# A change to a kernel

A Trainium2 kernel in raw Bass. Each change is traced through the code before it is run; then its result is given, and at the end why.

## The inputs

From the reference program:

~~~python
D_MODEL = 2048
BATCH = 1
SEQ = 256
DEPTH = 1
CHUNK = 64
HEAD_DIM = 64
SWA_HEADS = (D_MODEL // 2) // HEAD_DIM
SWA_KV_HEADS = 2
SWA_GROUP = SWA_HEADS // SWA_KV_HEADS
WINDOW = 128
WINDOW_CHUNKS = WINDOW // CHUNK
BAND = WINDOW_CHUNKS * CHUNK
SB_HEADS = (D_MODEL // 2) // HEAD_DIM
SB_BLOCK = 128
NUM_BUCKETS = 32
MAX_DISTANCE = 128
W_QA = SWA_HEADS * HEAD_DIM
W_KVA = SWA_KV_HEADS * HEAD_DIM
W_SB = SB_HEADS * HEAD_DIM
MIX_WIDTH = W_QA + W_SB
IN_WIDTH = W_QA + 2 * W_KVA + 3 * W_SB
SPLITS = (W_QA, W_QA + W_KVA, W_QA + 2 * W_KVA, W_QA + 2 * W_KVA + W_SB, W_QA + 2 * W_KVA + 2 * W_SB)
D_FF = -(-8 * D_MODEL // (3 * 256)) * 256
N_MOD = 6
EPS = 1e-6
kernel_name = "hybrid_swa_sink_stickbreak_adaln_block"
_drawn_inputs = setup_inputs
def setup_inputs(seed: int = 0) -> dict:
    key = jax.random.key(seed)
    ks = jax.random.split(key, 20)
    f32 = jnp.float32
    nrm = lambda k, shape, s: jax.random.normal(k, shape, f32) * s
    return {
        "x": nrm(ks[0], (BATCH, SEQ, D_MODEL), 1.0),
        "c": nrm(ks[1], (BATCH, D_MODEL), 1.0),
        "w_ada": nrm(ks[2], (DEPTH, D_MODEL, N_MOD * D_MODEL), 0.5 * D_MODEL ** -0.5),
        "b_ada": nrm(ks[3], (DEPTH, N_MOD * D_MODEL), 0.01),
        "g_mix": 1.0 + nrm(ks[4], (DEPTH, D_MODEL), 0.02),
        "w_in": nrm(ks[5], (DEPTH, D_MODEL, IN_WIDTH), D_MODEL ** -0.5),
        "b_in": nrm(ks[6], (DEPTH, IN_WIDTH), 0.02),
        "rel_bias": nrm(ks[7], (NUM_BUCKETS, SWA_HEADS), 0.5),
        "sinks": nrm(ks[8], (DEPTH, SWA_HEADS), 1.0),
        "g_out_a": 1.0 + nrm(ks[9], (DEPTH, W_QA), 0.02),
        "g_out_b": 1.0 + nrm(ks[10], (DEPTH, W_SB), 0.02),
        "w_o": nrm(ks[11], (DEPTH, MIX_WIDTH, D_MODEL), MIX_WIDTH ** -0.5),
        "b_o": nrm(ks[12], (DEPTH, D_MODEL), 0.02),
        "g_ffn": 1.0 + nrm(ks[13], (DEPTH, D_MODEL), 0.02),
        "w_gate": nrm(ks[14], (DEPTH, D_MODEL, D_FF), D_MODEL ** -0.5),
        "w_up": nrm(ks[15], (DEPTH, D_MODEL, D_FF), D_MODEL ** -0.5),
        "w_down": nrm(ks[16], (DEPTH, D_FF, D_MODEL), D_FF ** -0.5),
        "g_final": 1.0 + nrm(ks[17], (D_MODEL,), 0.02),
    }
def setup_inputs(seed=0):
    import zlib
    import numpy as np
    out = dict(_drawn_inputs(seed))
    spreads = {}
    factors = {'b_ada': 3.798,
     'g_mix': 8.0,
     'b_in': 3.714,
     'sinks': 8.0,
     'g_out_a': 8.0,
     'g_out_b': 8.0,
     'b_o': 8.0,
     'g_ffn': 8.0,
     'g_final': 2.838}
    for name, (base, spread) in spreads.items():
        noise = np.random.default_rng([zlib.crc32(name.encode()), seed]).standard_normal(out[name].shape)
        drawn = base * np.exp(spread * noise) if base else spread * noise
        out[name] = __import__('jax').numpy.asarray(drawn.astype(out[name].dtype))
    for name, factor in factors.items():
        out[name] = (out[name] * factor).astype(out[name].dtype)
    return out
~~~

## The kernel

This version passes the check below. Parts that the changes do not touch are left out, as marked.

~~~python
from contextlib import ExitStack
import math
import numpy as np
import concourse.bass as bass
from concourse import mybir
F32 = mybir.dt.float32
F32R = mybir.dt.float32r
BF16 = mybir.dt.bfloat16
ALU = mybir.AluOpType
ACT = mybir.ActivationFunctionType
P = 128
D = 2048
TOK = 256
NBLK = TOK // P
KC = D // P
FF = 5632
FC = FF // P
HEADS = 16
DH = 64
EPS = 1e-6
VECS = 89
SCALE = DH ** -0.5
SOFTPLUS_MAX = 40.0
NEG = -1e30
BUCKETS, MAX_DISTANCE, CHUNK = 32, 128, 64
REL = 2 * P + P - 1
QA, KA, VA, QS, KS, VS = 0, 1024, 1152, 1280, 2304, 3328
N = 512
HALF = 1024
GROUPS_IN = [("kvA", KA, "kv", 4), ("qA0", QA, "T", 8), ("qA1", QA + N, "T", 8),
             ("kS0", KS, "T", 8), ("qS0", QS, "T", 8), ("vS0", VS, "N", 8),
             ("kS1", KS + N, "T", 8), ("qS1", QS + N, "T", 8), ("vS1", VS + N, "N", 8)]
FIRST = [sum(g[3] for g in GROUPS_IN[:i]) for i in range(len(GROUPS_IN) + 1)]
IN_SLOTS = FIRST[-1]
OUT_SLOTS = 2 * 4 * 4
MAIN = IN_SLOTS + OUT_SLOTS
RING = 4
AHEAD = 3
F_ITERS = FF // N
F_SLOTS = 16
DOWN_BASE = MAIN + F_ITERS * F_SLOTS
DOWN_SLOTS = FC // 2
ADA_RING1 = 8
ADA_RING = 2
ADA_ITERS = 8
Z = 3
START = [13 + 2 * n for n in range(16)] + [45 + 2 * n for n in range(8)] + [63, 65, 66, 68, 70, 71, 73, 75]
STEP2, STEP3 = 3, 5
def heads_at(slot, lag):
    return [n for n in range(2 * HEADS) if START[n] + lag == slot]
def group_at(slot):
    for g in range(len(GROUPS_IN)):
        if slot < FIRST[g + 1]:
            return g, slot - FIRST[g], GROUPS_IN[g][3]
    s = slot - IN_SLOTS
    return len(GROUPS_IN) + s // 4, s % 4, 4
T_JOBS = ([(21, "gate1", 0), (22, "gate1", 1), (37, "gate1", 2), (38, "gate1", 3), (53, "col", 6)]
# ... lines 58 to 60 left out
def t_jobs_after(slot):
    return [(i, kind, j) for i, (at, kind, j) in enumerate(T_JOBS) if at == slot]
def fills_until(kind, index):
    return T0 + next(i for i, job in enumerate(T_JOBS) if job[1:] == (kind, index)) + 1
OA_DONE_SLOT = 53
OB_DONE_SLOT = 82
BO_SLOT = 64
def build(nc, x, c, w_ada, b_ada, g_mix, w_in, b_in, rel_bias, sinks, g_out_a, g_out_b, w_o, b_o,
          g_ffn, w_gate, w_up, w_down, g_final, ident_c, flip_c, tri_c, causal_c, band_c, onehot_c, out):
    x_d = x.rearrange("b (t p) d -> p (b t) d", p=P)
    out_d = out.rearrange("b (t p) d -> p (b t) d", p=P)
    w_ada, w_in, w_o, w_gate, w_up, w_down = (
        w.rearrange("l (k p) n -> p (l k) n", p=P) for w in (w_ada, w_in, w_o, w_gate, w_up, w_down))
    def over_partitions(row_ap, n):
        return row_ap.partition_broadcast(P)
    with ExitStack() as ctx:
        def sb(name, shape, dt=F32, stack=ctx):
            return stack.enter_context(nc.sbuf_tensor(name, shape, dt))
        def sem(name):
            return ctx.enter_context(nc.semaphore(name))
        resid = sb("resid", [P, NBLK, D])
# ... lines 82 to 84 left out
            gfin = sb("gfin", [P, D], F32, s)
            fin = sb("fin", [P, NBLK, D], F32, s)
# ... lines 87 to 95 left out
        acc = sb("acc", [P, 2, HALF])
        ada = sb("ada", [P, ADA_RING, HALF])
        stage = sb("stage", [P, 2, N])
        ident = sb("ident", [P, P])
# ... lines 100 to 102 left out
        c_act = sb("c_act", [P, KC])
# ... lines 104 to 106 left out
        ssq = sb("ssq", [P, 5, NBLK, 4])
        stat = sb("stat", [P, 30])
        with ExitStack() as a:
            with ExitStack() as s:
                ada1 = sb("ada1", [P, ADA_RING1, HALF], F32, s)
                flip = sb("flip", [P, P], F32, s)
                band = sb("band", [P, 2 * P], F32, s)
                band_bf = sb("band_bf", [P, 2 * P], BF16, s)
                onehot = sb("onehot", [BUCKETS, REL + 1], F32, s)
                rel_sb = sb("rel_sb", [BUCKETS, HEADS], F32, s)
# ... lines 117 to 142 left out
            tri = sb("tri", [P, P], F32, a)
            negones = sb("negones", [P, P], F32, a)
            causal_bf = sb("causal_bf", [P, P], BF16, a)
            ident_bf = sb("ident_bf", [P, P], BF16, a)
# ... lines 147 to 155 left out
        hid_hi = sb("hid_hi", [P, FC, TOK], F32R)
        hid_lo = sb("hid_lo", [P, FC, TOK], F32R)
        table_d = nc.dram_tensor("table_d", [HEADS, REL + 1], F32, kind="Internal")
        gemm = ctx.enter_context(nc.psum_tensor("gemm", [P, 4, N], F32))
        zb = ctx.enter_context(nc.psum_tensor("zb", [P, Z, N], F32))
        tb = ctx.enter_context(nc.psum_tensor("tb", [P, N], F32))
        const_in = sem("const_in")
        x_in = sem("x_in")
        vb_in = sem("vb_in")
        raw_in = [sem(f"raw_in{i}") for i in range(RING)]
        ada1_in = [sem(f"ada1_in{i}") for i in range(ADA_RING1)]
        ada_in = [sem(f"ada_in{i}") for i in range(ADA_RING)]
        hi_made = sem("hi_made")
# ... lines 169 to 173 left out
        acc_seed = sem("acc_seed")
        ada_used = sem("ada_used")
# ... lines 176 to 180 left out
        cast_made = sem("cast_made")
        cols_made = sem("cols_made")
        c_made = sem("c_made")
        ssq_made = sem("ssq_made")
# ... lines 185 to 187 left out
        diag_made = sem("diag_made")
# ... lines 189 to 213 left out
        up_free = sem("up_free")
        hid_high = sem("hid_high")
        stage_free = sem("stage_free")
        gate2_made = sem("gate2_made")
        gate2_kept = sem("gate2_kept")
        down_free = sem("down_free")
        gfin_in = sem("gfin_in")
        fin_made = sem("fin_made")
        stored = sem("stored")
        N_IN = len(GROUPS_IN)
        V_IN = [g for g, s in enumerate(GROUPS_IN) if s[2] == "N"]
        A_IN = [g for g, s in enumerate(GROUPS_IN) if s[2] == "T"]
        PAIRS_X, PAIRS_O = KC // 2, 4
        PART_A, PART_B, PART_2 = PAIRS_X, PAIRS_X + PAIRS_O, PAIRS_X + 2 * PAIRS_O
        ACT_MAIN = len(A_IN) + 1
        DVE_MAIN = len(V_IN) + 1 + 8
        def wait_banks(eng, g):
            if g < 2:
                return
            o = g - 2
            if o < N_IN and GROUPS_IN[o][2] != "N":
                eng.wait_ge(act_evicted, sum(1 for k in range(o + 1) if GROUPS_IN[k][2] != "N"))
            if o >= N_IN or GROUPS_IN[o][2] != "T":
                eng.wait_ge(dve_evicted, sum(1 for k in range(o + 1) if k >= N_IN or GROUPS_IN[k][2] != "T"))
        def banks(g):
            return 2 * (g % 2)
        block = ctx.enter_context(nc.Block())
        @block.sync
        def _(sp):
            for dst, src in ((ident[:], ident_c), (flip[:], flip_c), (tri[:], tri_c), (causal, causal_c),
                             (band[:], band_c), (onehot[:], onehot_c), (rel_sb[:], rel_bias)):
                sp.dma_start(dst, src).then_inc(const_in, 16)
            rows = lambda v: v.rearrange("l (r p) -> (l r) p", p=P)
            row = 0
            for src in (rows(c), rows(g_mix), rows(g_ffn), rows(g_out_a), rows(g_out_b),
                        rows(b_in[:, QS:QS + 1024]), rows(b_in[:, KS:KS + 1024]), rows(b_in[:, QA:QA + 1024]),
                        rows(b_in[:, KA:KA + P])):
                sp.dma_start(vecs[row:row + src.shape[0], :], src).then_inc(const_in, 16)
                row += src.shape[0]
            for b in range(NBLK):
                sp.dma_start(resid[:, b, :], x_d[:, b, :]).then_inc(x_in, 16)
            def load_first(k, q, kc):
                sp.dma_start(ada1[:, k % ADA_RING1, :], w_ada[:, kc, bass.ds(q * HALF, HALF)]
                             ).then_inc(ada1_in[k % ADA_RING1], 16)
            for k in range(ADA_RING1):
                load_first(k, 0, k)
            with sp.Fori(0, 3) as i:
                for k in range(KC):
                    sp.wait_ge(ada_used, i * KC + (k + 1))
                    load_first(k, i + (k + 8) // KC, (k + 8) % KC)
            for k in range(ADA_RING1):
                sp.wait_ge(ada_used, 3 * KC + k + 1)
                load_first(k, 3, k + 8)
            sp.dma_start(bvS[:], over_partitions(b_in[0, VS:VS + 1024], 1024)).then_inc(vb_in, 16)
# ... lines 268 to 286 left out
            def load_ada(k):
                q, kc = 4 + k // KC, k % KC
                if k >= ADA_RING:
                    sp.wait_ge(ada_used, 64 + k - ADA_RING + 1)
                sp.dma_start(ada[:, k % ADA_RING, :], w_ada[:, kc, q * HALF:(q + 1) * HALF]
                             ).then_inc(ada_in[k % ADA_RING], 16)
# ... lines 293 to 308 left out
            def gate_up(first, end, half):
                with sp.Fori(0, end - first) as i:
                    for k in range(F_SLOTS):
# ... lines 312 to 316 left out
                        if half is not None and k % 4 == 0:
                            j = k // 4
                            sp.wait_ge(ada_used, i * 4 + (160 + KC * half + j - ADA_RING + 1))
                            sp.dma_start(ada[:, j % ADA_RING, :],
                                         w_ada[:, bass.ds(i * 4 + j, 1), (10 + half) * HALF:(11 + half) * HALF]
                                         .rearrange("p k n -> p (k n)")).then_inc(ada_in[j % ADA_RING], 16)
            gate_up(0, 4, 0)
            gate_up(4, 8, 1)
            gate_up(8, F_ITERS, None)
            with sp.Fori(0, 2) as i:
                for s in range(2 * DOWN_SLOTS):
                    g, ss = divmod(s, DOWN_SLOTS)
                    sp.wait_ge(lo_made, i * (2 * DOWN_SLOTS) + (DOWN_BASE + s - RING + 1))
                    sp.dma_start(raw[:, s % RING, :].rearrange("p (k n) -> p k n", k=2),
                                 w_down[:, 2 * ss:2 * ss + 2, bass.ds(i * (2 * N) + g * N, N)]
                                 ).then_inc(raw_in[s % RING], 16)
            for b in range(NBLK):
                sp.wait_ge(fin_made, b + 1)
                sp.dma_start(out_d[:, b, :], fin[:, b, :]).then_inc(stored, 16)
            sp.wait_ge(stored, 16 * NBLK)
        @block.gpsimd
        def _(pool):
            nc.gpsimd.memset(ones[:], 1.0).then_inc(fills_made, 1)
            nc.gpsimd.memset(negones[:], -1.0).then_inc(fills_made, 1)
            for q in range(12):
                if 2 <= q < 6:
                    pool.wait_ge(tb_full, q)
                elif q >= 6:
                    pool.wait_ge(tb_full, fills_until(*{4: ("gate1", 1), 5: ("gate1", 3)}.get(q - 2, ("col", q - 2))))
                nc.gpsimd.memset(acc[:, q % 2, :], 0.0).then_inc(acc_clear, 1)
                pool.wait_ge(acc_clear, q + 1)
                pool.dma_start(acc[0:1, q % 2, :], b_ada[:, q * HALF:(q + 1) * HALF]).then_inc(acc_seed, 16)
                pool.wait_ge(acc_seed, 16 * (q + 1))
            pool.wait_ge(slot_used, DOWN_BASE)
            pool.dma_start(gfin[:], over_partitions(g_final, D)).then_inc(gfin_in, 16)
        @block.tensor
        def _(pe):
            mm, tr = nc.tensor.matmul, nc.tensor.transpose
            pe.wait_ge(const_in, 16 * 16)
            tr(tb[:, 0:VECS], vecs[0:VECS, :], ident[0:VECS, 0:VECS]).then_inc(tb_full, 1)
            mm(zb[0:HEADS, 0, 0:REL + 1], rel_sb[:], onehot[:], start=True, stop=True).then_inc(zb_full, 1)
            for j in range(PAIRS_X):
                if j == 0:
                    pe.wait_ge(diag_made, 2)
                    pe.wait_ge(x_in, 32)
                if j >= 2:
                    pe.wait_ge(zb_empty, j - 1)
# ... lines 364 to 369 left out
            pe.wait_ge(rows_in, 16)
            pe.wait_ge(cast_made, 3)
            for j in range(HEADS // 2):
                pe.wait_ge(zb_empty, PAIRS_X + j - 1)
# ... lines 374 to 377 left out
            def sum_cols(q):
                for n in range(8):
                    last = mm(tb[:, n:n + 1], acc[:, q % 2, n * P:(n + 1) * P], ones[:, 0:1],
                              start=True, stop=True, skip_group_check=True)
                return last
# ... lines 383 to 387 left out
            def tokens_out(g, r, kcs, first, last_kc, hi, lo, width=N, base=0, wbase=0, wstep=N):
                for j, kc in enumerate(kcs):
                    for b in range(NBLK):
                        o = gemm[:, banks(g) + b, 0:width] if width == N else gemm[:, banks(g) + 1, b * width:(b + 1) * width]
                        a_hi, a_lo = hi[:, kc, b * P:(b + 1) * P], lo[:, kc, b * P:(b + 1) * P]
                        h = w_hi[:, r, wbase + j * wstep:wbase + j * wstep + width]
                        l = w_lo[:, r, wbase + j * wstep:wbase + j * wstep + width]
                        st = first and j == 0 and (width == N or b == 0)
                        mm(o, a_hi, h, start=st, stop=False, skip_group_check=True)
                        mm(o, a_lo, h, start=False, stop=False, skip_group_check=True)
                        end = mm(o, a_hi, l, start=False, stop=(last_kc and j == len(kcs) - 1), skip_group_check=True)
                return end
            def columns_out(g, r, kcs, first, last_kc, hi, lo, ntiles=4, wstep=N):
                for j, kc in enumerate(kcs):
                    for n in range(ntiles):
                        o = gemm[:, banks(g) + n // 2, (n % 2) * TOK:(n % 2 + 1) * TOK]
                        h = w_hi[:, r, j * wstep + n * P:j * wstep + (n + 1) * P]
                        l = w_lo[:, r, j * wstep + n * P:j * wstep + (n + 1) * P]
                        st = first and j == 0 and n % 2 == 0
                        mm(o, h, hi[:, kc, :], start=st, stop=False, skip_group_check=True)
                        mm(o, h, lo[:, kc, :], start=False, stop=False, skip_group_check=True)
                        end = mm(o, l, hi[:, kc, :], start=False, stop=(last_kc and j == len(kcs) - 1), skip_group_check=True)
                return end
# ... lines 411 to 532 left out
            with pe.Fori(0, F_ITERS) as i:
                for k in range(F_SLOTS):
# ... lines 535 to 542 left out
                    columns_out(k // 8, k % RING, range(2 * s, 2 * s + 2), s == 0, s == 7, act_hi, act_lo
                                ).then_inc(slot_used, 1)
            pe.wait_ge(ada_used, 12 * KC)
            pe.wait_ge(zb_empty, 3 * PAIRS_X)
            pe.wait_ge(tb_empty, T0 + len(T_JOBS))
            for j in range(4):
                mm(zb[:, j, :] if j < Z else tb[:], ones[:], acc[:, j // 2, (j % 2) * N:(j % 2 + 1) * N],
                   start=True, stop=True).then_inc(gate2_made, 1)
            pe.wait_ge(stage_free, F_ITERS + 1)
            with pe.Fori(0, 2) as i:
                for s in range(2 * DOWN_SLOTS):
                    g, ss = divmod(s, DOWN_SLOTS)
                    if ss == 0:
                        pe.wait_ge(down_free, i * 2 + (g + 1))
                    pe.wait_ge(lo_made, i * (2 * DOWN_SLOTS) + (DOWN_BASE + s + 1))
                    tokens_out(g, s % RING, range(2 * ss, 2 * ss + 2), ss == 0, ss == DOWN_SLOTS - 1, hid_hi, hid_lo
                               ).then_inc(slot_used, 1)
        @block.scalar
        def _(act):
            A = nc.scalar.activation
            act.sem_inc(gate_free, 1)
            act.wait_ge(tb_full, 1)
            A(cols[:, 0:VECS], tb[:, 0:VECS], ACT.Copy).then_inc(cols_made, 1)
            act.wait_ge(cols_made, 1)
            act.sem_inc(tb_empty, 1)
            A(c_act[:], cols[:, 0:16], ACT.Silu).then_inc(c_made, 1)
            nc.scalar.preload_act_table_set("natural_log_exp_and_others")
            A(qbias[:, 0:8], cols[:, 64:72], ACT.Copy, scale=SCALE).then_inc(c_made, 1)
            A(qbias[:, 8:16], cols[:, 80:88], ACT.Copy, scale=SCALE).then_inc(c_made, 1)
            act.wait_ge(zb_full, 1)
            A(yT[0:HEADS, 0:2, :].rearrange("p a b -> p (a b)")[:, 0:REL + 1], zb[0:HEADS, 0, 0:REL + 1],
              ACT.Copy).then_inc(table_kept, 1)
            act.wait_ge(table_kept, 1)
            act.dma_start(table_d.ap(), yT[0:HEADS, 0:2, :].rearrange("p a b -> p (a b)")[:, 0:REL + 1]).then_inc(table_out, 16)
            act.wait_ge(table_out, 16)
            act.dma_start(table_rows[:], bass.AP(table_d, 0, [[1, P], [REL + 1, HEADS], [1, 2 * P]])).then_inc(rows_in, 16)
            def first_inv_rms(n):
                v, y = stat[:, 6 * n:6 * n + 2], stat[:, 6 * n + 2:6 * n + 4]
                act.wait_ge(mean_made, n + 1)
                A(y, v, ACT.Ln).then_inc(lns_made, 1)
                act.wait_ge(lns_made, n + 1)
                A(y, y, ACT.Exp, scale=-0.5).then_inc(inv_made, 1)
# ... lines 585 to 600 left out
            def split_pair(j, pair, src, scale, shift, hi, release=None):
                if j >= 2:
                    act.wait_ge(part_lo, j - 1)
                for cc in range(2):
                    k = 2 * pair + cc
                    A(stage[:, j % 2, cc * TOK:(cc + 1) * TOK], src(cc), ACT.Identity, scale=scale[:, k:k + 1],
                      bias=0.0 if shift is None else shift[:, k:k + 1]).then_inc(part_full, 1)
                act.wait_ge(part_full, 2 * j + 2)
                if release is not None:
                    act.sem_inc(release, 1)
                A(hi[:, 2 * pair:2 * pair + 2, :], stage[:, j % 2, :].rearrange("p (a b) -> p a b", a=2),
                  ACT.Copy).then_inc(part_hi, 1)
            def high(r, loaded, used):
                act.wait_ge(raw_in[r], loaded)
                if used is not None:
                    act.wait_ge(slot_used, used)
                A(w_hi[:, r, :], raw[:, r, :], ACT.Copy).then_inc(hi_made, 1)
# ... lines 618 to 622 left out
            def evict(g):
                kind = GROUPS_IN[g][2]
                name = GROUPS_IN[g][0]
                act.wait_ge(slot_used, FIRST[g + 1])
                if kind == "kv":
                    A(kA[0:DH, 0, :], gemm[0:DH, 0, 0:TOK], ACT.Identity, bias=cols[0:DH, 88:89])
                    A(kA[DH:P, 1, :], gemm[DH:P, 0, 0:TOK], ACT.Identity, bias=cols[DH:P, 88:89]).then_inc(act_evicted, 1)
                    return
                dst, first = {"qA0": (qA, 0), "qA1": (qA, 4), "kS0": (kS0, 0), "qS0": (qS0, 0),
                              "kS1": (kS1, 0), "qS1": (qS1, 0)}[name]
                for n in range(4):
                    src = gemm[:, banks(g) + n // 2, (n % 2) * TOK:(n % 2 + 1) * TOK]
                    col = 4 * int(name[-1]) + n
                    if name[0] == "q":
                        b = qbias[:, (8 if name[1] == "A" else 0) + col:(8 if name[1] == "A" else 0) + col + 1]
                        last = A(dst[:, first + n, :], src, ACT.Identity, bias=b, scale=SCALE)
                    else:
                        last = A(dst[:, first + n, :], src, ACT.Identity, bias=cols[:, 72 + col:73 + col])
                last.then_inc(act_evicted, 1)
            def softmax_exp(n):
                act.wait_ge(shifted, n + 1)
                pr = prob[:, n % Z, :]
                A(pr[:, 0:P], pr[:, 0:P], ACT.Exp, bias=negmax[:, n, 0:1], accum_out=den[:, n, 0:1])
                A(pr[:, P:3 * P], pr[:, P:3 * P], ACT.Exp, bias=negmax[:, n, 1:2],
                  accum_out=den[:, n, 1:2]).then_inc(exped, 1)
            def softplus(n):
                pr = prob[:, n % Z, :]
                act.wait_ge(shifted, n + 1)
                A(pr, pr, ACT.Exp).then_inc(exped, 1)
                act.wait_ge(exped, n + 1)
                A(pr, pr, ACT.Ln, bias=1.0).then_inc(logged, 1)
            def weights_out(n):
                act.wait_ge(second, n + 1)
                A(probT[:, n % Z, :], zb[:, n % Z, 0:3 * P], ACT.Copy if n < HEADS else ACT.Exp).then_inc(probs, 1)
            def t_take(i, kind, j):
                act.wait_ge(tb_full, T0 + i + 1)
                if kind == "gate1":
                    A(gate1[:, j * N:(j + 1) * N], tb[:], ACT.Copy).then_inc(tb_empty, 1)
                elif kind == "col":
                    A(mods[:, j // 2, (j % 2) * 8:(j % 2 + 1) * 8], tb[:, 0:8], ACT.Copy).then_inc(tb_empty, 1)
                else:
                    base, g0, hi = (PART_A, 48, oTa_hi) if kind == "oA" else (PART_B, 56, oTb_hi)
                    if kind == "oB" and j == 0:
                        act.wait_ge(slot_used, IN_SLOTS)
                    split_pair(base + j, j, lambda cc: tb[:, cc * TOK:(cc + 1) * TOK], cols[:, g0:g0 + 8], None, hi, tb_empty)
            sums = 2
            def squares(row, b, src, col=0, out=junk):
                nonlocal sums
                act.wait_ge(ssq_made, sums)
                sums += 1
                A(out[:, 0:src.shape[1]], src, ACT.Square,
                  accum_out=ssq[:, row, b, col:col + 1]).then_inc(ssq_made, 1)
# ... lines 675 to 709 left out
            with act.Fori(0, F_ITERS) as i:
                for k in range(F_SLOTS):
                    t = MAIN + k + AHEAD
                    high(t % RING, i * (4 * F_SLOTS) + 16 * (t // RING + 1), i * F_SLOTS + (t - RING + 1))
                    if k == 7:
                        act.wait_ge(slot_used, i * F_SLOTS + (MAIN + 8))
                        act.wait_ge(stage_free, i + 1)
                        A(stage[:], gemm[:, 0:2, :], ACT.Silu).then_inc(gate_free, 1)
                act.wait_ge(up_free, i + 2)
                A(hid_hi[:, bass.ds(i * 4, 4), :], stage[:].rearrange("p a (b t) -> p (a b) t", b=2),
                  ACT.Copy).then_inc(hid_high, 1)
            for j in range(4):
                act.wait_ge(gate2_made, 4)
# ... lines 723 to 726 left out
                    t = DOWN_BASE + k + AHEAD
                    high(t % RING, i * 16 + 16 * (t // RING + 1), i * RING + (t - RING + 1))
            nc.scalar.preload_act_table_set("natural_log_exp_and_others")
            t = DOWN_BASE + 4 * DOWN_SLOTS - 1
            high(t % RING, 16 * (t // RING + 1), t - RING + 1)
            for b in range(NBLK):
                act.wait_ge(down_free, 2 + 3)
                squares(4, b, resid[:, b, 0:3 * N], 0, square_out[:])
            for b in range(NBLK):
                act.wait_ge(down_free, 2 + 4)
                squares(4, b, resid[:, b, 3 * N:4 * N], 1, square_out[:])
            first_inv_rms(4)
        @block.vector
        def _(dve):
            V = nc.vector
            links = 0
            norms = 0
            def link(ins):
                nonlocal links
                links += 1
                ins.then_inc(chained, 1)
                dve.wait_ge(chained, links)
            def inv_rms(s, sums, width):
                nonlocal norms
                norms += 1
                v, y, t = (stat[:, s + 2 * j:s + 2 * j + 2] for j in range(3))
                V.tensor_scalar(v, sums, 1.0 / width, EPS, ALU.mult, ALU.add).then_inc(mean_made, 1)
                dve.wait_ge(inv_made, norms)
                link(V.scalar_tensor_tensor(t, y, -0.5, y, ALU.mult, ALU.mult))
                link(V.tensor_tensor(t, t, v, ALU.mult))
                link(V.scalar_tensor_tensor(v, t, 1.5, y, ALU.add, ALU.mult))
            dve.sem_inc(up_free, 1)
            dve.sem_inc(stage_free, 1)
            dve.sem_inc(down_free, 2)
            dve.wait_ge(const_in, 16 * 16)
            V.tensor_copy(ident_bf[:], ident[:]).then_inc(cast_made, 1)
            V.tensor_copy(causal_bf[:], causal).then_inc(cast_made, 1)
            V.tensor_copy(band_bf[:], band[:]).then_inc(cast_made, 1)
            dve.wait_ge(ssq_made, 2)
            inv_rms(0, ssq[:, 0, :, 0], D)
            for b in range(NBLK):
                V.tensor_scalar(diag[:, b, :], ident[:], stat[:, b:b + 1], None, ALU.mult).then_inc(diag_made, 1)
            dve.wait_ge(c_made, 3)
            def add_tile(q, kc, w, first_wait, before):
                if kc == 0:
                    dve.wait_ge(acc_seed, first_wait)
                else:
                    dve.wait_ge(ada_used, before)
                V.scalar_tensor_tensor(acc[:, q % 2, :], w, c_act[:, kc:kc + 1], acc[:, q % 2, :],
                                       ALU.mult, ALU.add).then_inc(ada_used, 1)
            with dve.Fori(0, 2) as i:
                for k in range(2 * KC):
                    dve.wait_ge(ada1_in[k % ADA_RING1], i * (16 * 2 * KC // ADA_RING1) + 16 * (k // ADA_RING1 + 1))
                    add_tile(k // KC, k % KC, ada1[:, k % ADA_RING1, :], i * 32 + 16 * (k // KC + 1), i * (2 * KC) + k)
            dve.wait_ge(tb_empty, T0)
            V.scalar_tensor_tensor(scale1[:], mods[:, 1, :], 1.0, cols[:, 16:32], ALU.add, ALU.mult).then_inc(scale_made, 1)
            def low(r, made, used):
                dve.wait_ge(hi_made, made)
                if used is not None:
                    dve.wait_ge(slot_used, used)
                V.tensor_tensor(w_lo[:, r, :], raw[:, r, :], w_hi[:, r, :].bitcast(F32), ALU.subtract).then_inc(lo_made, 1)
            def low_pair(j, pair, hi, lo):
                dve.wait_ge(part_hi, j + 1)
                V.tensor_tensor(lo[:, 2 * pair:2 * pair + 2, :], stage[:, j % 2, :].rearrange("p (a b) -> p a b", a=2),
                                hi[:, 2 * pair:2 * pair + 2, :].bitcast(F32), ALU.subtract).then_inc(part_lo, 1)
# ... lines 792 to 796 left out
            def evict(g):
                dve.wait_ge(slot_used, FIRST[g + 1])
                for b in range(NBLK):
                    if g == 0:
                        last = V.tensor_tensor(vA[:, b, :], gemm[:, 1, b * P:(b + 1) * P], bvA[:], ALU.add)
                    else:
                        dst, col = (vS0, 0) if g == 5 else (vS1, N)
                        last = V.tensor_tensor(dst[:, b, :], gemm[:, banks(g) + b, :], bvS[:, col:col + N], ALU.add)
                last.then_inc(dve_evicted, 1)
            def add_output(g):
                n = (g - N_IN) % 4
                dve.wait_ge(slot_used, IN_SLOTS + 4 * (g - N_IN + 1))
                for b in range(NBLK):
                    link(V.tensor_tensor(gated[:], gemm[:, banks(g) + b, :], gate1[:, n * N:(n + 1) * N], ALU.mult))
                    rs = resid[:, b, n * N:(n + 1) * N]
                    link(V.tensor_tensor(rs, rs, gated[:], ALU.add))
                dve.sem_inc(dve_evicted, 1)
            def shift(n):
                dve.wait_ge(scored, n + 1)
                z, pr = zb[:, n % Z, :], prob[:, n % Z, :]
                if n < HEADS:
                    V.tensor_tensor_reduce(pr[:, 0:P], z[:, 0:P], bias[:, n, P:2 * P], 1.0, sink[:, n:n + 1],
                                           ALU.add, ALU.max, rowmax[:, n, 0:1])
                    V.tensor_tensor_reduce(pr[:, P:3 * P], z[:, P:3 * P], bias[:, n, :], 1.0, sink[:, n:n + 1],
                                           ALU.add, ALU.max, rowmax[:, n, 1:2]).then_inc(maxed, 1)
                    dve.wait_ge(maxed, n + 1)
                    V.tensor_scalar(negmax[:, n, :], rowmax[:, n, :], -1.0, None, ALU.mult).then_inc(shifted, 1)
                else:
                    V.tensor_scalar(pr, z[:, 0:3 * P], SOFTPLUS_MAX, None, ALU.min).then_inc(shifted, 1)
            def softplus_max(n):
                dve.wait_ge(logged, n - HEADS + 1)
                pr = prob[:, n % Z, :]
                V.tensor_tensor(pr, zb[:, n % Z, 0:3 * P], pr, ALU.max).then_inc(broken, 1)
            def keep(n):
                dve.wait_ge(valued, n + 1)
                o, h = (oA, n) if n < HEADS else (oB, n - HEADS)
                V.tensor_copy(o[:, :, h, :], zb[:, n % Z, 3 * P:4 * P].rearrange("p (b d) -> p b d", b=NBLK)).then_inc(kept, 1)
            for u in range(MAIN):
                t = u + AHEAD
                low(t % RING, t + 1, t - RING + 1 if t >= RING else None)
                for n in heads_at(u, STEP3):
                    keep(n)
                for n in heads_at(u, 1):
                    if n >= HEADS:
                        softplus_max(n)
                if u + 1 in FIRST and GROUPS_IN[FIRST.index(u + 1) - 1][2] != "T":
                    evict(FIRST.index(u + 1) - 1)
                for n in heads_at(u, 0):
                    shift(n)
                if u == OA_DONE_SLOT:
                    dve.wait_ge(exped, HEADS)
                    V.tensor_tensor(sink_part[:], negmax[:], sink[:].unsqueeze(2).broadcast_to([P, HEADS, NBLK]),
                                    ALU.add).then_inc(sink_ready, 1)
                    dve.wait_ge(sink_exped, 1)
                    link(V.tensor_tensor(den[:], den[:], sink_part[:], ALU.add))
# ... lines 852 to 855 left out
                    last.then_inc(o_scaled, 1)
                    dve.wait_ge(ssq_made, 4)
                    inv_rms(6, ssq[:, 1, :, 0], HALF)
                    for b in range(NBLK):
                        last = V.tensor_scalar(oA[:, b, :, :], oA[:, b, :, :], stat[:, 6 + b:7 + b], None, ALU.mult)
                    last.then_inc(o_normed, 1)
                if u == OB_DONE_SLOT:
                    dve.wait_ge(ssq_made, 6)
                    inv_rms(12, ssq[:, 2, :, 0], HALF)
                    for b in range(NBLK):
# ... lines 866 to 872 left out
                        link(V.tensor_tensor(resid[:, b, :], resid[:, b, :], bo[:], ALU.add))
                for i, kind, j in t_jobs_after(u):
                    if kind in ("oA", "oB"):
                        low_pair((PART_A if kind == "oA" else PART_B) + j, j, *((oTa_hi, oTa_lo) if kind == "oA" else (oTb_hi, oTb_lo)))
                if u >= IN_SLOTS and (u - IN_SLOTS) % 4 == 3:
                    add_output(group_at(u)[0])
                if u < 6 * KC:
                    q = 4 + u // KC
                    dve.wait_ge(ada_in[u % ADA_RING], 16 * (u // ADA_RING + 1))
                    add_tile(q, u % KC, ada[:, u % ADA_RING, :], 16 * (q + 1), 4 * KC + u)
            dve.wait_ge(ssq_made, 6 + 8)
            link(V.tensor_reduce(stat[:, 18:20], ssq[:, 3, :, :], mybir.AxisListType.X, ALU.add))
            inv_rms(18, stat[:, 18:20], D)
            for b in range(NBLK):
                V.tensor_scalar(diag[:, b, :], ident[:], stat[:, 18 + b:19 + b], None, ALU.mult).then_inc(diag_made, 1)
            dve.wait_ge(tb_empty, T0 + len(T_JOBS))
            V.scalar_tensor_tensor(scale2[:], mods[:, 4, :], 1.0, cols[:, 32:48], ALU.add, ALU.mult).then_inc(scale_made, 1)
            for j in range(PAIRS_X):
                low_pair(PART_2 + j, j, act_hi, act_lo)
            def gate_up(first, end, half):
                with dve.Fori(0, end - first) as i:
                    for k in range(F_SLOTS):
                        t = MAIN + first * F_SLOTS + k + AHEAD
                        low(t % RING, i * F_SLOTS + (t + 1), i * F_SLOTS + (t - RING + 1))
                        if half is not None and k % 4 == 0:
                            j = k // 4
                            n = 6 * KC + KC * half + j
                            dve.wait_ge(ada_in[j % ADA_RING], i * 32 + 16 * (n // ADA_RING + 1))
                            dve.wait_ge(acc_seed, 16 * (11 + half))
                            dve.wait_ge(ada_used, i * 4 + (4 * KC + n))
                            V.scalar_tensor_tensor(acc[:, half, :], ada[:, j % ADA_RING, :], c_act[:, bass.ds(i * 4 + j, 1)],
                                                   acc[:, half, :], ALU.mult, ALU.add).then_inc(ada_used, 1)
                    dve.wait_ge(slot_used, i * F_SLOTS + (MAIN + (first + 1) * F_SLOTS))
                    dve.wait_ge(gate_free, i + (first + 2))
                    V.tensor_tensor(stage[:], stage[:], gemm[:, 2:4, :], ALU.mult).then_inc(up_free, 1)
                    dve.wait_ge(hid_high, i + (first + 1))
                    V.tensor_tensor(hid_lo[:, bass.ds(i * 4 + 4 * first, 4), :], stage[:].rearrange("p a (b t) -> p (a b) t", b=2),
                                    hid_hi[:, bass.ds(i * 4 + 4 * first, 4), :].bitcast(F32), ALU.subtract).then_inc(stage_free, 1)
            gate_up(0, 4, 0)
            gate_up(4, 8, 1)
            gate_up(8, F_ITERS, None)
            dve.wait_ge(gate2_kept, 1)
            for n in range(4):
                for s in range(DOWN_SLOTS):
                    t = DOWN_BASE + n * DOWN_SLOTS + s + AHEAD
                    if t < DOWN_BASE + 4 * DOWN_SLOTS:
                        low(t % RING, t + 1, t - RING + 1)
                dve.wait_ge(slot_used, DOWN_BASE + (n + 1) * DOWN_SLOTS)
                for b in range(NBLK):
                    link(V.tensor_tensor(stage[:, b, :], gemm[:, 2 * (n % 2) + b, :],
                                         acc[:, n // 2, (n % 2) * N:(n % 2 + 1) * N], ALU.mult))
                    rs = resid[:, b, n * N:(n + 1) * N]
                    link(V.tensor_tensor(rs, rs, stage[:, b, :], ALU.add))
                dve.sem_inc(down_free, 1)
            dve.wait_ge(ssq_made, 6 + 8 + 4)
            link(V.tensor_tensor(stat[:, 24:26], ssq[:, 4, :, 0], ssq[:, 4, :, 1], ALU.add))
            inv_rms(24, stat[:, 24:26], D)
            dve.wait_ge(gfin_in, 16)
            for b in range(NBLK):
                V.scalar_tensor_tensor(fin[:, b, :], resid[:, b, :], stat[:, 24 + b:25 + b], gfin[:], ALU.mult,
                                       ALU.mult).then_inc(fin_made, 1)
def shape_constants():
    f = np.float32
    i, j = np.arange(P)[:, None], np.arange(P)[None, :]
    ident = (i == j).astype(f)
    flip = (i + j == P - 1).astype(f)
    tri = -(i >= j).astype(f)
    causal = np.where(i < j, 0.0, NEG).astype(f)
    key = np.arange(2 * P)[None, :]
    behind = (2 + i // CHUNK) - key // CHUNK
    band = np.where((behind == 0) | (behind == 1), 0.0, NEG).astype(f)
    rel = np.arange(REL + 1) - (REL - P)
    nb = BUCKETS // 2
    near = nb // 2
    n = np.abs(rel)
    nf = np.maximum(n, 1).astype(f)
    large = near + (np.log(nf / f(near)) / f(math.log(MAX_DISTANCE / near)) * f(nb - near)).astype(np.int32)
    bucket = (rel > 0) * nb + np.where(n < near, n, np.minimum(large, nb - 1))
    onehot = (np.arange(BUCKETS)[:, None] == bucket[None, :]).astype(f)
    return {"ident_c": ident, "flip_c": flip, "tri_c": tri, "causal_c": causal, "band_c": band, "onehot_c": onehot}
_INS = ["x", "c", "w_ada", "b_ada", "g_mix", "w_in", "b_in", "rel_bias", "sinks", "g_out_a", "g_out_b", "w_o",
        "b_o", "g_ffn", "w_gate", "w_up", "w_down", "g_final"]
def kernel(**inputs):
# ... lines 956 to 961 left out
    for name, a in given.items():
        arrays[f"in_{name}"] = a
        args[name] = nc.dram_tensor(f"in_{name}", a.shape, mybir.dt.from_np(a.dtype), kind="ExternalInput").ap()
    out = nc.dram_tensor("out_dram", (1, TOK, D), F32, kind="ExternalOutput").ap()
# ... lines 966 to 969 left out
~~~

## The check

Each version is built for the chip and then run in the instruction-level simulator with its race detector on. The run must end, and the outputs must be finite and agree with the reference within bounds. A version can fail by a data race, a semaphore race, a deadlock, NaN or inf, wrong values, a read of memory that it has not written, or a refusal by the build. The simulator fills memory that was never written with NaN and refuses most reads of bytes that still belong to an earlier tile.

## Change 1, to the kernel above

~~~diff
--- before.py
+++ after.py
@@ -159,6 +159,7 @@
         gemm = ctx.enter_context(nc.psum_tensor("gemm", [P, 4, N], F32))
         zb = ctx.enter_context(nc.psum_tensor("zb", [P, Z, N], F32))
         tb = ctx.enter_context(nc.psum_tensor("tb", [P, N], F32))
+        vecs_in = sem("vecs_in")
         const_in = sem("const_in")
         x_in = sem("x_in")
         vb_in = sem("vb_in")
@@ -217,6 +218,8 @@
         gate2_made = sem("gate2_made")
         gate2_kept = sem("gate2_kept")
         down_free = sem("down_free")
+        norm_made = sem("norm_made")
+        fin1_made = sem("fin1_made")
         gfin_in = sem("gfin_in")
         fin_made = sem("fin_made")
         stored = sem("stored")
@@ -240,23 +243,24 @@
         block = ctx.enter_context(nc.Block())
         @block.sync
         def _(sp):
-            for dst, src in ((ident[:], ident_c), (flip[:], flip_c), (tri[:], tri_c), (causal, causal_c),
-                             (band[:], band_c), (onehot[:], onehot_c), (rel_sb[:], rel_bias)):
-                sp.dma_start(dst, src).then_inc(const_in, 16)
+            sp.dma_start(ident[:], ident_c).then_inc(vecs_in, 16)
             rows = lambda v: v.rearrange("l (r p) -> (l r) p", p=P)
             row = 0
             for src in (rows(c), rows(g_mix), rows(g_ffn), rows(g_out_a), rows(g_out_b),
                         rows(b_in[:, QS:QS + 1024]), rows(b_in[:, KS:KS + 1024]), rows(b_in[:, QA:QA + 1024]),
                         rows(b_in[:, KA:KA + P])):
-                sp.dma_start(vecs[row:row + src.shape[0], :], src).then_inc(const_in, 16)
+                sp.dma_start(vecs[row:row + src.shape[0], :], src).then_inc(vecs_in, 16)
                 row += src.shape[0]
-            for b in range(NBLK):
-                sp.dma_start(resid[:, b, :], x_d[:, b, :]).then_inc(x_in, 16)
             def load_first(k, q, kc):
                 sp.dma_start(ada1[:, k % ADA_RING1, :], w_ada[:, kc, bass.ds(q * HALF, HALF)]
                              ).then_inc(ada1_in[k % ADA_RING1], 16)
             for k in range(ADA_RING1):
                 load_first(k, 0, k)
+            for dst, src in ((tri[:], tri_c), (causal, causal_c), (flip[:], flip_c), (band[:], band_c),
+                             (onehot[:], onehot_c), (rel_sb[:], rel_bias)):
+                sp.dma_start(dst, src).then_inc(const_in, 16)
+            for b in range(NBLK):
+                sp.dma_start(resid[:, b, :], x_d[:, b, :]).then_inc(x_in, 16)
             with sp.Fori(0, 3) as i:
                 for k in range(KC):
                     sp.wait_ge(ada_used, i * KC + (k + 1))
@@ -330,10 +334,11 @@
                     sp.dma_start(raw[:, s % RING, :].rearrange("p (k n) -> p k n", k=2),
                                  w_down[:, 2 * ss:2 * ss + 2, bass.ds(i * (2 * N) + g * N, N)]
                                  ).then_inc(raw_in[s % RING], 16)
-            for b in range(NBLK):
-                sp.wait_ge(fin_made, b + 1)
-                sp.dma_start(out_d[:, b, :], fin[:, b, :]).then_inc(stored, 16)
-            sp.wait_ge(stored, 16 * NBLK)
+            for h in range(2):
+                for b, made in enumerate((fin_made, fin1_made)):
+                    sp.wait_ge(made, h + 1)
+                    sp.dma_start(out_d[:, b, h * HALF:(h + 1) * HALF], fin[:, b, h * HALF:(h + 1) * HALF]).then_inc(stored, 16)
+            sp.wait_ge(stored, 16 * 2 * NBLK)
         @block.gpsimd
         def _(pool):
             nc.gpsimd.memset(ones[:], 1.0).then_inc(fills_made, 1)
@@ -352,8 +357,9 @@
         @block.tensor
         def _(pe):
             mm, tr = nc.tensor.matmul, nc.tensor.transpose
-            pe.wait_ge(const_in, 16 * 16)
+            pe.wait_ge(vecs_in, 16 * 10)
             tr(tb[:, 0:VECS], vecs[0:VECS, :], ident[0:VECS, 0:VECS]).then_inc(tb_full, 1)
+            pe.wait_ge(const_in, 16 * 6)
             mm(zb[0:HEADS, 0, 0:REL + 1], rel_sb[:], onehot[:], start=True, stop=True).then_inc(zb_full, 1)
             for j in range(PAIRS_X):
                 if j == 0:
@@ -553,7 +559,7 @@
                 for s in range(2 * DOWN_SLOTS):
                     g, ss = divmod(s, DOWN_SLOTS)
                     if ss == 0:
-                        pe.wait_ge(down_free, i * 2 + (g + 1))
+                        pe.wait_ge(down_free, i * 4 + (2 * g + 2))
                     pe.wait_ge(lo_made, i * (2 * DOWN_SLOTS) + (DOWN_BASE + s + 1))
                     tokens_out(g, s % RING, range(2 * ss, 2 * ss + 2), ss == 0, ss == DOWN_SLOTS - 1, hid_hi, hid_lo
                                ).then_inc(slot_used, 1)
@@ -730,12 +736,16 @@
             t = DOWN_BASE + 4 * DOWN_SLOTS - 1
             high(t % RING, 16 * (t // RING + 1), t - RING + 1)
             for b in range(NBLK):
-                act.wait_ge(down_free, 2 + 3)
+                act.wait_ge(down_free, 4 + 2 * 3)
                 squares(4, b, resid[:, b, 0:3 * N], 0, square_out[:])
             for b in range(NBLK):
-                act.wait_ge(down_free, 2 + 4)
+                act.wait_ge(down_free, 4 + 2 * 3 + b + 1)
                 squares(4, b, resid[:, b, 3 * N:4 * N], 1, square_out[:])
             first_inv_rms(4)
+            act.wait_ge(norm_made, 1)
+            for h in range(2):
+                f = fin[:, 1, h * HALF:(h + 1) * HALF]
+                A(f, f, ACT.Copy, scale=stat[:, 25:26]).then_inc(fin1_made, 1)
         @block.vector
         def _(dve):
             V = nc.vector
@@ -757,15 +767,7 @@
                 link(V.scalar_tensor_tensor(v, t, 1.5, y, ALU.add, ALU.mult))
             dve.sem_inc(up_free, 1)
             dve.sem_inc(stage_free, 1)
-            dve.sem_inc(down_free, 2)
-            dve.wait_ge(const_in, 16 * 16)
-            V.tensor_copy(ident_bf[:], ident[:]).then_inc(cast_made, 1)
-            V.tensor_copy(causal_bf[:], causal).then_inc(cast_made, 1)
-            V.tensor_copy(band_bf[:], band[:]).then_inc(cast_made, 1)
-            dve.wait_ge(ssq_made, 2)
-            inv_rms(0, ssq[:, 0, :, 0], D)
-            for b in range(NBLK):
-                V.tensor_scalar(diag[:, b, :], ident[:], stat[:, b:b + 1], None, ALU.mult).then_inc(diag_made, 1)
+            dve.sem_inc(down_free, 4)
             dve.wait_ge(c_made, 3)
             def add_tile(q, kc, w, first_wait, before):
                 if kc == 0:
@@ -774,10 +776,25 @@
                     dve.wait_ge(ada_used, before)
                 V.scalar_tensor_tensor(acc[:, q % 2, :], w, c_act[:, kc:kc + 1], acc[:, q % 2, :],
                                        ALU.mult, ALU.add).then_inc(ada_used, 1)
-            with dve.Fori(0, 2) as i:
-                for k in range(2 * KC):
-                    dve.wait_ge(ada1_in[k % ADA_RING1], i * (16 * 2 * KC // ADA_RING1) + 16 * (k // ADA_RING1 + 1))
-                    add_tile(k // KC, k % KC, ada1[:, k % ADA_RING1, :], i * 32 + 16 * (k // KC + 1), i * (2 * KC) + k)
+            for k in range(KC):
+                dve.wait_ge(ada1_in[k % ADA_RING1], 16 * (k // ADA_RING1 + 1))
+                add_tile(0, k, ada1[:, k % ADA_RING1, :], 16, k)
+            dve.wait_ge(const_in, 16 * 6)
+            V.tensor_copy(ident_bf[:], ident[:]).then_inc(cast_made, 1)
+            V.tensor_copy(causal_bf[:], causal).then_inc(cast_made, 1)
+            V.tensor_copy(band_bf[:], band[:]).then_inc(cast_made, 1)
+            dve.wait_ge(ssq_made, 2)
+            inv_rms(0, ssq[:, 0, :, 0], D)
+            for b in range(NBLK):
+                V.tensor_scalar(diag[:, b, :], ident[:], stat[:, b:b + 1], None, ALU.mult).then_inc(diag_made, 1)
+            for q in range(1, 4):
+                dve.wait_ge(acc_seed, 16 * (q + 1))
+                with dve.Fori(0, KC // ADA_RING1) as i:
+                    for k in range(ADA_RING1):
+                        dve.wait_ge(ada1_in[k], i * 16 + 16 * (q * KC // ADA_RING1 + 1))
+                        dve.wait_ge(ada_used, i * ADA_RING1 + (q * KC + k))
+                        V.scalar_tensor_tensor(acc[:, q % 2, :], ada1[:, k, :], c_act[:, bass.ds(i * ADA_RING1 + k, 1)],
+                                               acc[:, q % 2, :], ALU.mult, ALU.add).then_inc(ada_used, 1)
             dve.wait_ge(tb_empty, T0)
             V.scalar_tensor_tensor(scale1[:], mods[:, 1, :], 1.0, cols[:, 16:32], ALU.add, ALU.mult).then_inc(scale_made, 1)
             def low(r, made, used):
@@ -834,11 +851,15 @@
             for u in range(MAIN):
                 t = u + AHEAD
                 low(t % RING, t + 1, t - RING + 1 if t >= RING else None)
-                for n in heads_at(u, STEP3):
+                for n in heads_at(u, STEP3 + 1):
                     keep(n)
                 for n in heads_at(u, 1):
                     if n >= HEADS:
                         softplus_max(n)
+                if u < 6 * KC:
+                    q = 4 + u // KC
+                    dve.wait_ge(ada_in[u % ADA_RING], 16 * (u // ADA_RING + 1))
+                    add_tile(q, u % KC, ada[:, u % ADA_RING, :], 16 * (q + 1), 4 * KC + u)
                 if u + 1 in FIRST and GROUPS_IN[FIRST.index(u + 1) - 1][2] != "T":
                     evict(FIRST.index(u + 1) - 1)
                 for n in heads_at(u, 0):
@@ -876,10 +897,6 @@
                         low_pair((PART_A if kind == "oA" else PART_B) + j, j, *((oTa_hi, oTa_lo) if kind == "oA" else (oTb_hi, oTb_lo)))
                 if u >= IN_SLOTS and (u - IN_SLOTS) % 4 == 3:
                     add_output(group_at(u)[0])
-                if u < 6 * KC:
-                    q = 4 + u // KC
-                    dve.wait_ge(ada_in[u % ADA_RING], 16 * (u // ADA_RING + 1))
-                    add_tile(q, u % KC, ada[:, u % ADA_RING, :], 16 * (q + 1), 4 * KC + u)
             dve.wait_ge(ssq_made, 6 + 8)
             link(V.tensor_reduce(stat[:, 18:20], ssq[:, 3, :, :], mybir.AxisListType.X, ALU.add))
             inv_rms(18, stat[:, 18:20], D)
@@ -917,20 +934,26 @@
                     t = DOWN_BASE + n * DOWN_SLOTS + s + AHEAD
                     if t < DOWN_BASE + 4 * DOWN_SLOTS:
                         low(t % RING, t + 1, t - RING + 1)
+                if n == 3:
+                    dve.wait_ge(gfin_in, 16)
+                    for b in range(NBLK):
+                        V.tensor_tensor(fin[:, b, 0:3 * N], resid[:, b, 0:3 * N], gfin[:, 0:3 * N], ALU.mult)
                 dve.wait_ge(slot_used, DOWN_BASE + (n + 1) * DOWN_SLOTS)
                 for b in range(NBLK):
                     link(V.tensor_tensor(stage[:, b, :], gemm[:, 2 * (n % 2) + b, :],
                                          acc[:, n // 2, (n % 2) * N:(n % 2 + 1) * N], ALU.mult))
                     rs = resid[:, b, n * N:(n + 1) * N]
-                    link(V.tensor_tensor(rs, rs, stage[:, b, :], ALU.add))
-                dve.sem_inc(down_free, 1)
+                    V.tensor_tensor(rs, rs, stage[:, b, :], ALU.add).then_inc(down_free, 1)
+            dve.wait_ge(down_free, 4 + 8)
+            for b in range(NBLK):
+                link(V.tensor_tensor(fin[:, b, 3 * N:4 * N], resid[:, b, 3 * N:4 * N], gfin[:, 3 * N:4 * N], ALU.mult))
             dve.wait_ge(ssq_made, 6 + 8 + 4)
             link(V.tensor_tensor(stat[:, 24:26], ssq[:, 4, :, 0], ssq[:, 4, :, 1], ALU.add))
             inv_rms(24, stat[:, 24:26], D)
-            dve.wait_ge(gfin_in, 16)
-            for b in range(NBLK):
-                V.scalar_tensor_tensor(fin[:, b, :], resid[:, b, :], stat[:, 24 + b:25 + b], gfin[:], ALU.mult,
-                                       ALU.mult).then_inc(fin_made, 1)
+            dve.sem_inc(norm_made, 1)
+            for h in range(2):
+                f = fin[:, 0, h * HALF:(h + 1) * HALF]
+                V.tensor_scalar(f, f, stat[:, 24:25], None, ALU.mult).then_inc(fin_made, 1)
 def shape_constants():
     f = np.float32
     i, j = np.arange(P)[:, None], np.arange(P)[None, :]
~~~

### Trace

**Step 1. The hunks in order.**
- New semaphores `vecs_in`, `norm_made`, `fin1_made`.
- Sync: `ident` and nine `vecs` loads count on `vecs_in`; eight `w_ada` tiles go ahead of six constants on `const_in`, then `x`.
- Sync tail: four half-row stores, waiting on `fin_made` and `fin1_made`.
- PE head: waits `vecs_in` 160, later `const_in` 96.
- PE down: wait becomes `i * 4 + (2 * g + 2)`.
- ACT tail: new `down_free` thresholds; scales `fin[:, 1]` with `stat[:, 25:26]`.
- DVE head: `down_free` starts at 4; adaLN chunk q=0 comes before the casts and `diag`, q=1..3 after in short `Fori` loops.
- DVE main loop: `keep` moves from lag `STEP3` to `STEP3 + 1`; `add_tile` moves ahead of `evict` and `shift`.
- DVE tail: `fin` is written in two parts, `down_free` rises per block b, and the final scale is split between DVE and ACT.

**Step 2. Load counts.** `vecs_in` gets 1 + 9 increments of 16 = 160, matching `16 * 10`. `const_in` gets tri, causal, flip, band, onehot, rel_sb = 96, matching `16 * 6`. DVE no longer waits for `ident` directly. It first waits `c_made` 3, which ACT raises after `tb_full` 1, from the transpose behind `vecs_in` 160. That chain covers `ident`; `band`, `causal` and `tri` are behind `const_in` 96. Any further `const_in` wait would be in lines left out.

**Step 3. The adaLN loops.** For q=0, tile k waits `ada1_in[k % 8]` at 16 or 32 and `ada_used` k. For q=1, i=0, k=0: `ada1_in[0]` at 16·(2+1)=48, the third load of slot 0, and `ada_used` 16. For q=2, i=1, k=3: 16+16·5=96, the sixth load, and `ada_used` 8+35=43. For q=3, i=1, k=7: 16+16·7=128, the eighth and last load, `ada_used` 63. Sync's loop reloads slot k after `ada_used` i·16+k+1, so each load has its consumer. Can q=0 starve on PE? Its seed is issued by `for q in range(12)` with no `tb_full` wait for q<2, so it needs nothing from PE beyond the opening transpose. q=2 needs `tb_full` 2, from PE work behind `diag_made`, and `diag` is now made before q=1. No cycle there.

**Step 4. `add_tile` moved earlier within u.** At u=32 (q=6) the seed needs the fill for gate1 1, at slot 22; at u=48, gate1 3, slot 38; at u=64, col 6, slot 53. These lie well behind the DVE's position. The slot for col 7, needed at u=80, is in left-out lines.

**Step 5. `keep` one slot later: does `zb` still turn around?** Bank `n % Z` with Z=3 carries head n: scores in columns 0:384, read by `z = zb[:, n % Z, :]`, and the value product in 384:512, read by `zb[:, n % Z, 3 * P:4 * P]` in `keep`. Head n+3 reuses the bank. DVE does `shift(n+3)` at u = START[n+3], beginning with `dve.wait_ge(scored, n + 1)`, and now does `keep(n)` at u = START[n]+6. In one u, `keep` comes before `shift`.

First trip: START[0]=13, START[3]=19. `keep(0)` is at 19 and precedes `shift(3)` at 19. Middle: START[15]=43, `keep(15)` at 49; START[18]=49, again in time. START[20]=53, START[23]=59, in time.

The later entries are closer. START[24..31] = 63, 65, 66, 68, 70, 71, 73, 75. START[27] − START[24] = 68 − 63 = 5. Old code: `keep(24)` at u=68, just before `shift(27)` at u=68. New code: `keep(24)` at u=69, after `shift(27)`. The same gap of 5 occurs for 25→28, 26→29, 27→30 and 28→31, so 5 is exactly the smallest distance the schedule has, equal to `STEP3`.

**Step 6. Following u=68.** DVE issues `low(71 % 4)`. `heads_at(68, 6)` asks for START=62: none. `heads_at(68, 1)` asks for 67: none. `add_tile` and then `shift(27)` follow, waiting `scored` ≥ 28. PE must therefore finish the scores of head 27 in bank 27 % 3 = 0. Head 24 also has bank 0, and its value product there is not evicted until `keep(24)` at u=69, behind the waiting DVE.

The score function is left out, so its wait cannot be quoted. What would it need? In the passing version `keep(24)`, a DVE read, and the score of head 27, a PE write, both touch bank 0 around slot 68. The Trainium skill's PSUM page says that two engines on one bank and quadrant at once collide even at disjoint columns, so something had to order the read before the write. In the old order `keep(24)` precedes `shift(27)`, and the score must precede `shift(27)`. Among printed increments, `.then_inc(kept, 1)` is the one attached to that read. A score waiting for `kept` ≥ 25 fits the printed code.

With that wait, the circle is: DVE waits `scored` 28; PE waits `kept` 25; `kept` 25 is DVE's next-slot work. `kept` stands at 24, since `keep(23)` ran at u=65. Neither moves. If instead only the value step waits on `kept`, this circle does not close, with the score ordered before `keep(24)` through `shift`. That depends on the unseen line.

**Step 7. `oA` and `oB` deadlines.** `keep(15)` at 49 precedes `OA_DONE_SLOT` 53; `keep(31)` at 81 precedes 82. Both hold.

**Step 8. The tail.** `down_free` is 4+2 per group. PE group n waits 2n+2: 2, 4, 6, 8; group 2 reuses banks 0 and 1 after group 0's two adds bring 6. ACT waits 10 (group 2 done), then 11 and 12. The `fin` product at n == 3 reads `resid` group 2 without a direct wait, but `low` in group 3 passes `slot_used` that depends on later `lo_made` values, e.g. slot count 70 needs `low(69)`, issued after those adds. The last `fin` quarter waits `down_free` 12. `fin1_made` and `fin_made` reach 2 each, and `stored` reaches 64.

**Step 9. ACT's final operand.** `A(f, f, ACT.Copy, scale=stat[:, 25:26])` follows `norm_made`, raised after the linked write of `stat[:, 24:26]`. The skill's ScalarE page allows a per-partition scale; whether the builder restricts it for Copy is not settled there, a small risk.

**Step 10. Weighing.** Counts in the head and tail close. The fault met first is in the main loop at u=68: `shift(27)` stands ahead of `keep(24)` on one in-order engine while both heads share a bank. The schedule's smallest gap of 5 fits a dependence on `keep` at lag 5. The expected outcome is a hang, with the unseen score wait as the main doubt.

Verdict before the run: it deadlocks (chance of passing: 16 in 100).

### Result

The version deadlocked.

~~~text
DeadlockException: Deadlock detected!
simulate(): machine quiescent with 21 timeline(s) still parked — deadlock:
  Core 0: PE waits for DVE, DVE waits for PE.
  The program has branches, so an instruction said to be still to come may never run.
  Core 0: PE is stuck at I-3534 (Matmult, kernel.py:462): kept (Sem156) is 24 and must be >= 25. DVE I-7266 (TensorCopy, kernel.py:850) would add 1, but comes 3 instructions after I-7261, where DVE is stuck; 7 more instructions would add to it.
  Core 0: DVE is stuck at I-7261 (TensorScalarPtr, kernel.py:842): scored (Sem147) is 27
~~~

## Trying a fix

Step 6 found this fault. The PE's wait for `kept` 25 is its inferred wait of head 27's score for `keep(24)`; the DVE at `scored` 27 is in `shift(27)`, needing 28. From head 24 on, `keep` needs lag `STEP3`; earlier heads can retain the later lag.

~~~diff
--- before.py
+++ after.py
@@ -852,5 +852,5 @@
                 t = u + AHEAD
                 low(t % RING, t + 1, t - RING + 1 if t >= RING else None)
-                for n in heads_at(u, STEP3 + 1):
+                for n in heads_at(u, STEP3 + (u < START[24] + STEP3)):
                     keep(n)
                 for n in heads_at(u, 1):
~~~

Heads 0 to 23 keep lag 6, ending with `keep(23)` at 65; heads 24 to 31 use lag 5, from 68 to 80. No head is skipped or repeated, and `keep(24)` precedes `shift(27)`, as do the later pairs with gap 5. The remaining risks are the moved `add_tile` at slot 80, whose seed rests on left-out jobs, and the rewritten tail, which the deadlocked run never reached. Chance of passing: 80 in 100.

The patched version passed the check.

The pass, not run on a chip, confirms that restoring the order for the late heads cures the cycle; the moved `add_tile` and the tail passed with it, untested alone. Lag 6 is given up for heads 24 to 31. The try's "From head 24 on, `keep` needs lag `STEP3`" is too wide: only 24 to 28 have a successor 5 slots later, and 29 to 31 have no head n+3. The I-3534 reading rests on a left-out line.

## Why change 1 failed

The rule, from the code and the message: before the DVE waits in `shift(n + 3)`, `keep(n)` must stand ahead of it in the same stream, because the two heads share a `zb` bank. Before the change lag 5 met the smallest gap of 5 exactly, with `keep` printed ahead of `shift` in a slot. A chip would likely hang too: the Trainium skill's page on debugging hangs lists unsatisfiable semaphore waits as a cause.

The trace in hindsight. Steps 5 and 6 decided it and hold: the first computed the gap of 5 over the irregular end of `START`, the second followed u=68 to the circle. Step 6 rested on a left-out PE wait, inferred from the shared bank; the message confirms a PE wait on `kept` at 25. Its alternative, that the new version would run on, is ruled out by the stall. The doubt in step 9 about a per-partition scale on `ACT.Copy` is settled for the check, since the patched version keeps that line, and the counts of step 8 were first run to their end there.

To carry over. When an eviction is moved later in a software-pipelined schedule, compute the smallest distance between two users of the same rotating bank over the whole start table, irregular tail included, and see that the eviction is still issued before its own engine waits for the next user's result.
